# A change to a kernel

A Trainium2 kernel in raw Bass. Each change is traced through the code before it is run; then its result is given, and at the end why.

## The inputs

From the reference program:

~~~python
D_MODEL = 1024
BATCH = 1
SEQ = 128
DEPTH = 2
DEC_BATCH = 1
DEC_SEQ = 512
PAST_LEN = 128
GRID_W = 64
HY_W = D_MODEL // 2
HY_BANDS = 16
HY_FEAT = 1 + 2 * HY_BANDS
HY_HIDDEN = 64
SHORT_CONV = 3
SSM_W = D_MODEL // 2
SSM_HEAD_DIM = 64
SSM_HEADS = SSM_W // SSM_HEAD_DIM
SSM_GROUPS = 2
SSM_STATE = 64
SSM_CHUNK = 128
XBC_W = SSM_W + 2 * SSM_GROUPS * SSM_STATE
N_HEADS = 8
KV_HEADS = 2
HEAD_DIM = 64
Q_PER_KV = N_HEADS // KV_HEADS
ATT_W = N_HEADS * HEAD_DIM
KV_W = KV_HEADS * HEAD_DIM
WINDOW = 128
ATT_BLOCK = 128
BAND = ATT_BLOCK + 2 * WINDOW
ROPE_BASE = 10000.0
N_BRANCH = 3
FFN_HIDDEN = ((8 * D_MODEL + 3 * 256 - 1) // (3 * 256)) * 256
SPLIT_SIZES = (3 * HY_W, SSM_W, XBC_W, 2 * SSM_HEADS, ATT_W, KV_W, KV_W, N_BRANCH * D_MODEL)
SPLIT_IDX = tuple(int(s) for s in np.cumsum(SPLIT_SIZES)[:-1])
N_IN = sum(SPLIT_SIZES)
EPS = 1e-6
kernel_name = 'hybrid_dit_prefix_hyena_ssd_swa_step'
F32 = jnp.float32
~~~

The reference program's inputs, by name, type and shape:

~~~text
x_prompt: float32 [1, 128, 1024]
x_sample: float32 [1, 512, 1024]
c: float32 [1, 1024]
cache_k: float32 [1, 2, 128, 2, 64]
cache_v: float32 [1, 2, 128, 2, 64]
state_ssm: float32 [1, 2, 2, 8, 64, 64]
c_ctx: float32 [1024]
ada_w: float32 [2, 1024, 6144]
ada_b: float32 [2, 6144]
norm_mix_pre: float32 [2, 1024]
norm_mix_post: float32 [2, 1024]
norm_ffn_pre: float32 [2, 1024]
norm_ffn_post: float32 [2, 1024]
w_in: float32 [2, 1024, 6672]
hy_conv_w: float32 [2, 3, 1536]
hy_conv_b: float32 [2, 1536]
hy_w1: float32 [2, 33, 64]
hy_b1: float32 [2, 64]
hy_freq1: float32 [2, 64]
hy_w2: float32 [2, 64, 64]
hy_b2: float32 [2, 64]
hy_freq2: float32 [2, 64]
hy_w3: float32 [2, 64, 2048]
hy_decay: float32 [2, 2048]
hy_bias: float32 [2, 2, 512]
ssm_conv_w: float32 [2, 3, 768]
ssm_conv_b: float32 [2, 768]
ssm_a_log: float32 [2, 2, 8]
ssm_dt_bias: float32 [2, 2, 8]
ssm_d: float32 [2, 2, 8]
ssm_norm: float32 [2, 512]
attn_sink: float32 [2, 8]
hy_proj: float32 [2, 512, 1024]
ssm_proj: float32 [2, 512, 1024]
attn_proj: float32 [2, 512, 1024]
w_out: float32 [2, 1024, 1024]
ffn_w_gate: float32 [2, 1024, 2816]
ffn_w_up: float32 [2, 1024, 2816]
ffn_w_down: float32 [2, 2816, 1024]
~~~

## The kernel

This version passes the check below. Parts that the changes do not touch are left out, as marked.

~~~python
from contextlib import ExitStack
import numpy as np
import concourse.bass as bass
from concourse import mybir
ALU = mybir.AluOpType
ACT = mybir.ActivationFunctionType
F32 = mybir.dt.float32
F32R = mybir.dt.float32r
P = 128
D = 1024
DEPTH = 2
LP, LS = 128, 512
T = LP + LS
NT = T // P
# ... lines 15 to 43 left out
for _n, _w in (("ident", P), ("ones", P), ("eps", 1), ("pick", 2), ("t_le_i", P), ("t_ge_i", P), ("t_gt_j", P), ("t_lt_j", P), ("rotate", P), ("gather", 16),
               ("cos", LS), ("sin", LS), ("mask", 512), ("mask_first", 384), ("dft_c_p", P), ("dft_s_p", P),
# ... lines 46 to 56 left out
def constant_tables():
    c = np.zeros((P, N_CONST + N_DFT), np.float64)
    def put(name, a):
        at, w = CONST[name]
# ... lines 61 to 69 left out
    rot = np.zeros((P, P))
    for m in range(P):
        if m % 32 < 16:
            rot[m + 16, m] = -1.0
        else:
            rot[m - 16, m] = 1.0
    put("rotate", rot)
# ... lines 77 to 84 left out
    put("sin", np.sin(ang))
    before = np.where(f >= p, 0.0, NEG)
    after = np.where(f <= p, 0.0, NEG)
# ... lines 88 to 90 left out
    i = np.arange(LP)
    angle = np.pi * np.outer(i, i + 0.5) / LP
    for kind, wave in (("c", np.cos(angle)), ("s", np.sin(angle))):
        put(f"dft_{kind}_p", wave)
        put(f"dft_{kind}_p_t", wave.T / LP)
    u, token = np.arange(LH), np.arange(LS).reshape(P, 4).T.reshape(-1)
    angle = np.pi * np.outer(u[:P] + 0.5, token) / LS
    for kind, wave in (("cos_", np.cos(angle)), ("sin_", np.sin(angle))):
# ... lines 99 to 101 left out
    for parity, name in enumerate(("even", "odd")):
        angle = np.pi * np.outer(bins + 0.5, np.concatenate([token[P * parity:P * (parity + 1)], token[P * (parity + 2):P * (parity + 3)]])) / LS
        for kind, wave in (("cos_", np.cos(angle)), ("sin_", np.sin(angle))):
            put(kind + name + "_t", wave.reshape(2, P, LH).transpose(1, 0, 2) / LS)
    t = np.concatenate([np.arange(LP) / LP, latents_by_residue(np.arange(LS) / LS)])
# ... lines 107 to 110 left out
def filter_features():
    t = np.concatenate([np.arange(LP) / LP, latents_by_residue(np.arange(LS) / LS)])
    ang = 2.0 * np.pi * t[None] * np.arange(1, BANDS + 1)[:, None]
    return np.concatenate([t[None], np.cos(ang), np.sin(ang)]).astype(np.float32)
# ... lines 115 to 138 left out
def build(nc, A, O, known):
    tiles = ExitStack()
    with tiles:
# ... lines 142 to 146 left out
        def K(name, a=0, b=None, rows=P):
            at, w = CONST[name]
            if at >= N_CONST:
                return residual[0:rows, at - N_CONST + a:at - N_CONST + (w if b is None else b)]
            return const[0:rows, at + a:at + (w if b is None else b)]
# ... lines 152 to 176 left out
        DFT_AT = 20760
        arena, arena_parts = sb_and_parts("arena", DFT_AT + KD * T + 2 * 512)
        ps = tiles.enter_context(nc.psum_tensor("ps", [P, 4 * 1024], F32))
        tensor_done, vector_done = sem("tensor_done"), sem("vector_done")
# ... lines 181 to 189 left out
        Tn, Vc, Sc, Gp = (Steps(known.get(e, {})) for e in "TVSG")
        def slot(s):
            return ps[:, 1024 * s:1024 * s + 1024]
# ... lines 193 to 196 left out
        def token_tiles(s):
            return ps[:, 1024 * s + 384:1024 * s + 1024]
# ... lines 199 to 204 left out
    return {"T": Tn.named, "V": Vc.named, "S": Sc.named, "G": Gp.named}
def programs(nc, A, O, env):
    K, tiled, xT, hT, ring, pcols, bcols, modTs = (
        env[n] for n in ("K", "tiled", "xT", "hT", "ring", "pcols", "bcols", "modTs"))
    scale_pres, gain_posts, condT, dt_bias, neg_a = (
        env[n] for n in ("scale_pres", "gain_posts", "condT", "dt_bias", "neg_a"))
    dskip2, dskip, sinks, arena, slot, tokens = (env[n] for n in ("dskip2", "dskip", "sinks", "arena", "slot", "tokens"))
    tensor_done, vector_done, scalar_done, pool_done = (env[n] for n in ("tensor_done", "vector_done", "scalar_done", "pool_done"))
    weights_in, hidden_in, ada_in, dft_in = (env[n] for n in ("weights_in", "hidden_in", "ada_in", "dft_in"))
    normed_parts, ring_parts, arena_parts, token_tiles, DFT_AT = (
        env[n] for n in ("normed_parts", "ring_parts", "arena_parts", "token_tiles", "DFT_AT"))
# ... lines 216 to 223 left out
    Tn, Vc, Sc, Gp = (env[n] for n in ("Tn", "Vc", "Sc", "Gp"))
# ... lines 225 to 235 left out
    xbc = tiled(arena, 2560, 6)
    BT, CT = xbc[:, 4, :], xbc[:, 5, :]
    x_tok = arena[:, 6400:6400 + NT * 512].rearrange("p (c n) -> p c n", c=NT)
    B_tok = arena[:, 8960:8960 + T].rearrange("p (c n) -> p c n", c=NT)
    at = 8960 + T
# ... lines 241 to 249 left out
    xdt = [[arena[:, at:at + 512], arena[:, at + 512:at + 1024]],
# ... lines 251 to 266 left out
    xskip = xbc[:, 0:4, :]
# ... lines 268 to 270 left out
    x2T = tiled(arena, 2560, 4)
# ... lines 272 to 287 left out
    hyY = tiled(arena, 5120, 4)
    U_c, U_s = (resid[:, N_DFT + 512 * i:N_DFT + 512 * (i + 1)] for i in range(2))
    T_c, T_s = (arena[:, DFT_AT + KD * T + 512 * i:DFT_AT + KD * T + 512 * (i + 1)] for i in range(2))
    K_sums = {"cos": (T_c, T_s), "sin": (U_c, U_s)}
    U_sums = {"cos": (conv_raw[0][:, 0:512], conv_raw[1][:, 0:512]), "sin": (rstd_buf[:, 0:512], lnvar_buf[:, 0:512])}
    prod_a, prod_b = arena[:, 17920:18432], arena[:, 18432:18944]
    hb_tmp = [[arena[:, 14720:15232], arena[:, 15232:15744]], [prod_a, prod_b]]
    attY = tiled(arena, 2560, 4)
    qT = [act[0], act[1], arena[:, 18944:18944 + T], arena[:, 19584:19584 + T]]
    kT = arena[:, 18200:18200 + T]
    v_att = arena[:, 10880:10880 + T].rearrange("p (c n) -> p c n", c=NT)
    k_rows = arena[:, 11520:11520 + P]
    kc_rows = arena[:, 20248:20248 + P]
# ... lines 301 to 313 stand in the diff
    y_lo = [tiled(arena_parts, a, 4) for a in (5120, 0, 2560)]
    hi_a = [arena_parts[:, 16000 + T * i:16000 + T * (i + 1)] for i in range(4)]
    hi_b = [arena_parts[:, a:a + T] for a in (18560, 19200, 19840, DFT_AT + KD * T)]
    y_hi = [hi_a, hi_b, hi_a]
    m_lo = tiled(arena_parts, 7680, 8)
    m_hi = [arena_parts[:, a + T * i:a + T * (i + 1)] for a in (5120, 0) for i in range(4)]
    mix = tiled(arena, DFT_AT, 8)
    A_WIDTH = [T * nf for _, nf in FPARTS]
# ... lines 322 to 336 left out
    def layer_blocks(l):
# ... lines 338 to 351 left out
        for j in range(3):
            w_in_block(("xbc", j), "parts", IN_XBC + QT * P * j)
# ... lines 354 to 391 left out
    index = {blk[0]: n for n, blk in enumerate(blocks)}
# ... lines 393 to 427 left out
    def weights(pe, *key):
        landed(pe, index[key])
        return raw_view(index[key])
# ... lines 431 to 467 left out
    def tile_raw(l, kind, o):
        key = (l, kind, o // QT)
        return index[key], raw_view(index[key])[:, :, P * (o % QT):P * (o % QT) + P]
# ... lines 471 to 481 left out
    def take(pe, *name, reuse=None):
        key = Tn.key(*name[1:])
        s = order[0] if reuse is None else [u and u[1] for u in uses].index(reuse)
        if uses[s]:
            engine, old = uses[s]
            if engine == "V":
                pe.wait_ge(vector_done, Vc.at(old))
            else:
                pe.wait_ge(scalar_done, Sc.at(old))
        uses[s] = name[0], key
        order.remove(s)
        order.append(s)
        Tn.named[("slot",) + key] = s
        return s
    def w_used_of(key):
        Tn.mark("used", index[key])
    def w_used(*name):
        w_used_of((Tn.layer,) + name)
    def used(*name):
        return Tn.known.get(("slot",) + Tn.key(*name), 0)
# ... lines 502 to 508 left out
    def dense_half(pe, dst, w, at, rhs, half, after=None):
# ... lines 510 to 557 left out
        Sc(sc.activation(lnvar, tokens(s), ACT.Ln, scale=1.0 / width, bias=K("eps")).then_inc(scalar_done, 1), "ln", name)
        sc.wait_ge(scalar_done, Sc["ln", name])
        Sc(sc.activation(rstd, lnvar, ACT.Exp, scale=-0.5).then_inc(scalar_done, 1), "rstd", name)
# ... lines 561 to 567 left out
    SPANS = (((0, LP, 0), (LP, T // 2, 1)), ((T // 2, T, 1),))
# ... lines 569 to 687 left out
    def rows_evicted(sc, owner, j):
        sc.wait_ge(tensor_done, Tn["mrow", owner, j])
        n = ada_order.index((owner, j))
# ... lines 691 to 741 left out
    def ada_columns(pe, owner, j):
        pe.wait_ge(scalar_done, Sc["mrow", owner, j])
        s = take(pe, "V", "mcol", owner, j)
        rows = mod_rows[ada_order.index((owner, j)) % 2]
# ... lines 746 to 749 left out
    def seam_columns(pe, owner, j):
        pe.wait_ge(scalar_done, Sc["mrow", owner, j + 1])
        s = take(pe, "V", "mcol", owner, j + 1)
        for i in range(2):
            rows = mod_rows[ada_order.index((owner, j + i)) % 2]
# ... lines 755 to 759 left out
    def opening_tensor(pe, q):
# ... lines 761 to 768 left out
        for half in range(2):
# ... lines 770 to 774 left out
            slots = [take(pe, "S", "seam", q, "first", half, reuse=turned),
                     take(pe, "SV"[i], "seam", q, "second", half, reuse=summed)]
# ... lines 777 to 784 left out
    UNITS = [(b, t) for b in range(NT) for t in range(4)]
# ... lines 786 to 789 left out
    with nc.Block() as block:
        @block.tensor
        def _(pe):
            def rows_turned(pe, owner):
                pe.wait_ge(rows_in, 160 * (owner + 1))
                s = take(pe, "V", "pcol", owner)
# ... lines 796 to 804 left out
            def first_columns(j):
                pe.wait_ge(scalar_done, Sc["mrow", "first", j])
                s = take(pe, "V", "mcol", "first", j)
# ... lines 808 to 813 left out
            for k in range(KD):
                s = take(pe, "V", "xT", k)
                for n in range(NT):
                    m = pe.transpose(token_tiles(s)[:, n * P:(n + 1) * P], xrows[:, n, k * P:(k + 1) * P], K("ident"))
                Tn(m.then_inc(tensor_done, 1), "xT", k)
            pe.wait_ge(scalar_done, Sc["cond"])
            s = take(pe, "V", "cond")
# ... lines 821 to 833 left out
            for l in range(DEPTH):
                at_layer(l)
                def hidden(n, lhs, rhs):
                    s = take(pe, "V", "arg", n)
# ... lines 838 to 854 left out
                for o in range(6):
                    if o == 1:
                        s = take(pe, "V", "dt_tok")
# ... lines 858 to 861 left out
                    if o % QT == 0:
                        w = weight_parts(pe, "xbc", o // QT)
                    s = take(pe, "V", "conv", "xbc", o)
                    Tn(dense_parts(pe, s, w, o % QT, h1).then_inc(tensor_done, 1), "conv", "xbc", o)
                    if o % QT == QT - 1:
                        w_used("xbc", o // QT)
# ... lines 868 to 871 left out
                s = take(pe, "V", "H0")
# ... lines 873 to 875 left out
                pe.wait_ge(vector_done, Vc["dA"])
                s = take(pe, "S", "decays")
                for r, tri in enumerate(("t_gt_j", "t_lt_j")):
                    pe.matmul(slot(s)[:, 40 * r:40 * r + 40].rearrange("p (c h) -> p c h", c=NT), K(tri),
                              dA[:, :, 8 * r:8 * r + 8], start=True, stop=True)
                dAg = dA.rearrange("p c (r g h) -> p c r g h", r=2, g=2)
                for g in range(2):
                    for r in range(2):
# ... lines 884 to 892 stand in the diff
                def decay_sums(c, r):
                    pe.wait_ge(pool_done, Gp["dA_tri", c, r])
                    s = take(pe, "S", "seg", c, r)
                    for half in range(2):
                        m = pe.matmul(slot(s)[:, 512 * half:512 * half + 512], K(("t_gt_j", "t_lt_j")[r]),
                                      dA_tri[:, r, 512 * half:512 * half + 512], start=True, stop=True)
                    Tn(m.then_inc(tensor_done, 1), "seg", c, r)
                    if c >= 1:
                        s = take(pe, "S", "acc", c, r)
                        for g in range(2):
                            m = pe.matmul(slot(s)[64 * g:64 * g + 64, 0:512], K("ones", 0, 64),
                                          dA_tri[:, r, 512 * g:512 * g + 512], start=True, stop=True)
                        Tn(m.then_inc(tensor_done, 1), "acc", c, r)
                def scores_of(c):
                    s = take(pe, "V", "G", c)
                    for g in range(2):
# ... lines 909 to 914 stand in the diff
                for i, (c, r) in enumerate(CHAIN):
                    if i % 2:
                        ada_rows(pe, l, IN_CHAIN[i // 2])
                    elif i:
                        ada_columns(pe, l, IN_CHAIN[i // 2 - 1])
                    pe.wait_ge(vector_done, Vc["xw", c, r])
                    s = take(pe, "V", "state", c, r)
                    for g in range(2):
# ... lines 923 to 926 left out
                s = take(pe, "V", "end_rows")
# ... lines 928 to 932 left out
                def outputs(c):
                    pe.wait_ge(vector_done, Vc["S", c, 1])
                    s = take(pe, "V", "y", c)
                    for pair in range(2):
                        four = [(g, 2 * pair + e, slot(s)[64 * e:64 * e + 64, 512 * g + 128 * pair:512 * g + 128 * pair + 128])
                                for g in range(2) for e in range(2)]
                        for r in range(2):
                            for g, hh, dst in four:
                                h = 4 * g + hh
                                m = pe.matmul(dst, xdt[c % 2][r][:, 64 * h:64 * h + 64],
# ... lines 943 to 956 left out
                def filter_tile(i, c):
                    pe.wait_ge(w3_in, 64 * (l + 1))
                    pe.wait_ge(scalar_done, Sc["hid", 2])
                    s = take(pe, "V", "filt", i, c)
# ... lines 961 to 980 left out
                def filter_transform(i):
                    for kind, rhs in (("cos", fsum[i]), ("sin", fdif[i])):
                        s = take(pe, "S", "K", i, kind)
                        waved(s, 0, kind, rhs, 2)
                        Tn(waved(s, 512, kind, rhs, 1, 3).then_inc(tensor_done, 1), "K", i, kind)
                    s = take(pe, "V", "K", i, "first")
                    waved(s, 0, "cos", fsum[i], 0)
                    Tn(waved(s, 512, "sin", fdif[i], 0).then_inc(tensor_done, 1), "K", i, "first")
                    s = take(pe, "S", "K", i, "rest")
                    waved(s, 0, "cos", fdif[i], 1, -3)
                    Tn(waved(s, 512, "sin", fsum[i], 1, -3).then_inc(tensor_done, 1), "K", i, "rest")
                def transform(name, i, rhs):
                    for kind in ("cos", "sin"):
                        for half, reader in ((1, "S"), (0, "V")):
# ... lines 995 to 998 left out
                def product_ready(i):
                    pe.wait_ge(vector_done, Vc["Y", i, 1])
                def hy_project(o):
                    pe.wait_ge(vector_done, Vc["tile lo", "hy", o])
                    s = take(pe, "V", "conv", "hy", o)
# ... lines 1004 to 1006 left out
                def turn(b, o):
# ... lines 1008 to 1010 left out
                    by_residue = raw[:, LP:T].rearrange("p (n four) -> p four n", four=4)
                    for c in range(NT):
                        src = raw[:, 0:LP] if c == 0 else by_residue[:, c - 1, :]
                        m = pe.transpose(token_tiles(s)[:, c * P:(c + 1) * P], src, K("ident"))
# ... lines 1015 to 1027 left out
                edges("U", 0, v_tok, v_tok, "V")
# ... lines 1029 to 1034 left out
                def input_tokens(c):
                    if c == 0:
                        pe.wait_ge(vector_done, Vc["Y", 0, "p"])
                    elif c == 1:
                        product_ready(0)
                    s = take(pe, "V", "z1", c, reuse=(l, "q", 0) if c == 1 else None)
# ... lines 1041 to 1043 left out
                    else:
                        parity, j = (c - 1) % 2, (c - 1) // 2
                        for a in range(2):
                            at = LH * a + P * j
                            pe.matmul(slot(s)[:, 0:512], K(INVERSE[parity][0], at, at + P), Yr[0][:, 1 + parity + 2 * a, :],
                                      start=a == 0, stop=False)
                            m = pe.matmul(slot(s)[:, 0:512], K(INVERSE[parity][1], at, at + P), Ys[0][:, 1 + parity + 2 * a, :],
# ... lines 1051 to 1060 left out
                edges("U", 1, x1_tok, x1_tok, "V")
                filter_transform(1)
                transform("U", 1, x1_tok)
                def turned_pairs(o):
                    s = take(pe, "V", "rot", o)
                    pe.wait_ge(scalar_done, Sc["q", o])
                    src = qT[o] if o < 4 else kT
                    Tn(pe.matmul(slot(s)[:, 0:512], K("rotate"), src[:, LP:T], start=True, stop=True)
                       .then_inc(tensor_done, 1), "rot", o)
                def scores(n):
                    b, t = UNITS[n]
                    s = take(pe, "V", "max", n)
                    for g in range(2):
                        q = qT[t][64 * g:64 * g + 64, b * P:(b + 1) * P]
                        if b == 0:
                            m = pe.matmul(slot(s)[:, 512 * g:512 * g + 128], q, kT[64 * g:64 * g + 64, 0:P], start=True, stop=True)
                        else:
                            lo, hi = max(1, b - 1), min(NT, b + 2)
                            pe.matmul(slot(s)[:, 512 * g:512 * g + 128], q, kcT[64 * g:64 * g + 64, :], start=True, stop=True)
                            m = pe.matmul(slot(s)[:, 512 * g + 128:512 * g + 128 + (hi - lo) * P], q,
                                          kT[64 * g:64 * g + 64, lo * P:hi * P], start=True, stop=True)
                    Tn(m.then_inc(tensor_done, 1), "scores", n)
# ... lines 1083 to 1089 left out
                turned_pairs(0)
                product_ready(1)
                for o in range(4):
                    if o:
                        turned_pairs(o)
                    s = take(pe, "V", "hyY", o)
                    oc = slice(o * P, (o + 1) * P)
                    pe.matmul(token_tiles(s)[:, 0:LP], Yr[1][:, 0, oc], K("dft_c_p_t"), start=True, stop=False)
                    pe.matmul(token_tiles(s)[:, 0:LP], Ys[1][:, 0, oc], K("dft_s_p_t"), start=False, stop=True)
                    for parity in range(2):
                        dst = token_tiles(s)[:, LP + LH * parity:LP + LH * (parity + 1)]
                        for a in range(2):
                            q = 1 + parity + 2 * a
# ... lines 1103 to 1111 stand in the diff
                    m = pe.transpose(token_tiles(s)[:, c * P:(c + 1) * P], vT[:, c * P:(c + 1) * P], K("ident"))
                Tn(m.then_inc(tensor_done, 1), "v")
                pe.wait_ge(cache_in, 32 * (l + 1))
                s = take(pe, "S", "kcT")
                pe.transpose(slot(s)[:, 0:P], kc_rows, K("ident"))
                Tn(pe.transpose(slot(s)[:, 512:640], kT[:, 0:P], K("ident")).then_inc(tensor_done, 1), "kcT")
                def turn_probs(n):
                    b, t = UNITS[n]
                    pe.wait_ge(vector_done, Vc["probs", n])
                    s = take(pe, "S", "PT", n)
                    for g in range(2):
                        for j in range(n_keys(b)):
                            m = pe.transpose(slot(s)[:, 512 * g + 128 * j:512 * g + 128 * (j + 1)],
                                             S_sb[n % 3][:, g, 128 * j:128 * (j + 1)], K("ident"))
                    Tn(m.then_inc(tensor_done, 1), "PT", n)
                def values(n):
                    b, t = UNITS[n]
                    pe.wait_ge(scalar_done, Sc["PT", n])
                    s = take(pe, "V", "att", n)
                    kt = key_tiles(b)
                    for j, c in enumerate(kt):
                        v = v_ctx if c < 0 else v_att[:, c, :]
                        for g in range(2):
# ... lines 1135 to 1145 stand in the diff
                    if n >= 3:
                        values(n - 3)
                for b in range(3):
                    for oq in range(4):
                        w = weight_parts(pe, "gate", oq, b)
                        for o in range(QT):
                            s = take(pe, "S", "gate", oq, b, o)
                            Tn(dense_parts(pe, s, w, o, h2).then_inc(tensor_done, 1), "gate", oq, b, o)
                        w_used("gate", oq, b)
                        w = weight_parts(pe, "proj", oq, b)
                        for o in range(QT):
                            s = take(pe, "V", "proj", oq, b, o)
# ... lines 1158 to 1169 left out
                for i, (f0, nf) in enumerate(FPARTS):
# ... lines 1171 to 1184 left out
                    if i < LAST:
                        for o in range(KD):
                            if o % QT == 0:
                                w = weight_parts(pe, "down", i, o // QT)
                            s = take(pe, "V" if i else "S", "down", i, o)
# ... lines 1190 to 1203 left out
        def _(dve):
# ... lines 1205 to 1209 left out
            def modulation(owner, lo, n, *name):
# ... lines 1211 to 1213 left out
                got = slot(used("mcol", *name))[:, 0:2 * n].rearrange("p (n c) -> p n c", c=2)
                Vc(dve.tensor_tensor(modTs[owner][:, lo:lo + n, :], got, b, ALU.add).then_inc(vector_done, 1), "mcol", *name)
# ... lines 1216 to 1234 left out
            for k in range(KD):
                dve.wait_ge(tensor_done, Tn["xT", k])
                Vc(dve.tensor_copy(xT[:, k, :], token_tiles(used("xT", k))).then_inc(vector_done, 1), "xT", k)
# ... lines 1238 to 1249 left out
            for l in range(DEPTH):
                at_layer(l)
                pcol, bcol, modT = pcols[l], bcols[l], modTs[l]
                opening_vector(dve, 2 * l - 1, [split_index("xbc", 0)], (lambda: seam_modulation(2 * l - 1)) if l else None)
# ... lines 1254 to 1286 left out
                split_lo(dve, split_index("xbc", 1))
                def conv(kind, o, dst, name):
                    dve.wait_ge(tensor_done, Tn["conv", kind, o])
                    src = tokens(used("conv", kind, o))
                    n = {"xbc": 6, "hy": 12}[kind]
                    tag = {"xbc": "ssm", "hy": "hy"}[kind]
# ... lines 1293 to 1297 left out
                    for lo, hi in ((0, LP), (LP, T)):
# ... lines 1299 to 1334 left out
                for o in range(6):
                    if o % QT == 0:
                        if o == QT:
                            split_lo(dve, split_index("xbc", o // QT) + 1)
# ... lines 1339 to 1341 left out
                    conv("xbc", o, xbc[:, o, :], ("conv4", "xbc", o))
# ... lines 1343 to 1351 left out
                for c in range(NT):
                    dve.wait_ge(tensor_done, Tn["x_tok", c])
                    s = used("x_tok", c)
                    Vc(dve.tensor_copy(x_tok[:, c, :], slot(s)[:, 0:512]).then_inc(vector_done, 1))
                    Vc(dve.tensor_copy(B_tok[:, c, :], slot(s)[:, 512:640]).then_inc(vector_done, 1), "x_tok", c)
                def heads(x):
                    return x.rearrange("p (h n) -> p h n", h=HEADS)
                def dt_of(c, r):
                    return dts[:, c, 8 * r:8 * r + 8].unsqueeze(2).broadcast_to([P, HEADS, HD])
                def masked_scores(c):
                    dve.wait_ge(tensor_done, Tn["G", c])
                    s = used("G", c)
                    for r, tri in enumerate(("t_le_i", "t_ge_i")):
# ... lines 1365 to 1375 stand in the diff
                        if c:
                            cb = CT[:, c * P:(c + 1) * P].unsqueeze(1).broadcast_to([P, 4, P])
                            d = C_dec[c % 2][:, r, :].rearrange("p (h n) -> p h n", h=4)
                            Vc(dve.tensor_tensor(d, d, cb, ALU.mult).then_inc(vector_done, 1))
                        dve.wait_ge(vector_done, Vc["G", c])
                        ev = E_seg[c % 2][:, r, :].rearrange("p (g h n) -> p g h n", g=2, h=4)
                        Vc(dve.tensor_tensor(ev, ev, G_tri[c % 2][:, r].unsqueeze(2).broadcast_to([P, 2, 4, P]), ALU.mult)
                           .then_inc(vector_done, 1), "S", c, r)
# ... lines 1384 to 1386 left out
                def weighted(i):
                    c, r = CHAIN[i]
                    xwi = heads(xw[i % 2])
                    weight = w_end[:, r, c, :].unsqueeze(2).broadcast_to([P, HEADS, HD])
                    Vc(dve.tensor_tensor(xwi, heads(x_tok[:, c, :]), weight, ALU.mult).then_inc(vector_done, 1), "xw", c, r)
                weighted(0)
                masked_scores(0)
                for i, (c, r) in enumerate(CHAIN):
                    if i and i % 2 == 0:
# ... lines 1396 to 1401 stand in the diff
                        Vc(dve.tensor_copy(H_end[:, r, :], got).then_inc(vector_done, 1), "state", c, r)
                        continue
                    to = c + 1 if r == 0 else c - 1
                    dec = chunk_decay[:, c, r, :].unsqueeze(2).broadcast_to([P, 4, 64])
                    Vc(dve.tensor_tensor(H[:, r, to - 1, :].rearrange("p (h n) -> p h n", h=4),
                                         H[:, r, c - 1, :].rearrange("p (h n) -> p h n", h=4), dec, ALU.mult)
                       .then_inc(vector_done, 1))
                    dve.wait_ge(vector_done, Vc.count)
                    Vc(dve.tensor_tensor(H[:, r, to - 1, :], H[:, r, to - 1, :], got, ALU.add)
# ... lines 1411 to 1414 left out
                def outputs(c):
                    dve.wait_ge(tensor_done, Tn["y", c])
                    if c == 0:
                        dve.wait_ge(scalar_done, Sc["xskip"])
                    yv = xskip.rearrange("p (g o) n -> p g o n", g=2)[:, :, :, c * P:(c + 1) * P]
                    got = slot(used("y", c)).rearrange("p (g o n) -> p g o n", g=2, o=4)[:, :, 0:2, :]
                    Vc(dve.tensor_tensor(yv, yv, got, ALU.add)
                       .then_inc(vector_done, 1), "y", c)
# ... lines 1423 to 1428 stand in the diff
                dve.wait_ge(vector_done, Vc.count)
                for o in range(4):
                    Vc(dve.tensor_tensor(zg[:, o, :], zg[:, o, :], xskip[:, o, :], ALU.mult).then_inc(vector_done, 1), "yz", o)
                for o in range(2, 4):
                    tile_lo(dve, l, "hy", o)
                def ssm_normed():
                    dve.wait_ge(scalar_done, Sc["rstd", "ssm"])
                    for o in range(4):
# ... lines 1437 to 1455 left out
                def spectrum(i):
# ... lines 1457 to 1467 left out
                    def first_sums(dst, kind, total, rest):
                        dve.wait_ge(tensor_done, Tn["U", i, kind, 0])
                        dve.wait_ge(scalar_done, Sc["U", i, kind, 1])
                        got = slot(used("U", i, kind, 0))
                        op(dst[:, 1, :], got[:, 0:512], dst[:, 2, :], ALU.add)
                        op(dst[:, 3, :], got[:, 0:512], dst[:, 2, :], ALU.subtract)
                        op(total, got[:, 512:1024], dst[:, 4, :], ALU.add)
                        op(rest, got[:, 512:1024], dst[:, 4, :], ALU.subtract, "U", i, kind, 0)
# ... lines 1476 to 1479 left out
                    complex_product(Yr[i][:, 0, :], Ys[i][:, 0, :], ur, us, Kr[i][:, 0, :], Ks[i][:, 0, :], "Y", i, "p")
                    Vc.mark("U", i, "p")
                    dve.wait_ge(tensor_done, Tn["K", i, "first"])
                    dve.wait_ge(scalar_done, Sc["K", i, "sin"])
                    first = slot(used("K", i, "first"))
                    for n, dst in enumerate((Kr[i], Ks[i])):
                        got = first[:, 512 * n:512 * n + 512]
                        op(dst[:, 1, :], got, dst[:, 2, :], ALU.add)
                        op(dst[:, 3, :], got, dst[:, 2, :], ALU.subtract, "K", i, "first")
                    for dst, kind in ((Yr[i], "cos"), (Ys[i], "sin")):
                        first_sums(dst, kind, *U_sums[kind])
                    (cos_total, cos_rest), (sin_total, sin_rest) = U_sums["cos"], U_sums["sin"]
# ... lines 1492 to 1505 left out
                    for a in range(2):
# ... lines 1507 to 1509 left out
                        if (i, a) == (0, 1):
                            conv("hy", 9, x2T[:, 1, :], ("conv4", "hy", 9))
# ... lines 1512 to 1518 left out
                        op(Ys[i][:, g - 1, :], ys, ys_mirror, ALU.subtract, "Y", i, a)
                        if (i, a) == (0, 0):
                            conv("hy", 8, x2T[:, 0, :], ("conv4", "hy", 8))
# ... lines 1522 to 1537 left out
                conv("hy", 10, x2T[:, 2, :], ("conv4", "hy", 10))
                input_tokens(0)
                conv("hy", 11, x2T[:, 3, :], ("conv4", "hy", 11))
                for c in range(1, NT):
                    input_tokens(c)
                    filter_tile(1, c - 1)
                    if c == 2:
                        tile_lo(dve, l, "q", 1)
                filter_tile(1, NT - 1)
                for o in range(2, 4):
                    tile_lo(dve, l, "q", o)
# ... lines 1549 to 1574 stand in the diff
                    b, _ = UNITS[n]
                    w = n_keys(b) * P
                    mask = K("mask_first") if b == 1 else K("mask")
                    dve.wait_ge(tensor_done, Tn["scores", n])
                    if n >= 3:
                        dve.wait_ge(tensor_done, Tn["PT", n - 3])
                    for g in range(2):
                        Vc(dve.tensor_tensor_reduce(out=S_sb[n % 3][:, g, 0:w], in0=slot(used("max", n))[:, 512 * g:512 * g + w],
                                                    in1=mask[:, 0:w], scale=-HD ** -0.5, scalar=sink_of(n, g), op0=ALU.add,
                                                    op1=ALU.min, accum_out=stat[:, n, g:g + 1]).then_inc(vector_done, 1), "max", n)
                def softmax_scale(n):
                    b, _ = UNITS[n]
                    w = n_keys(b) * P
                    dve.wait_ge(scalar_done, Sc["exp", n])
                    Vc(dve.reciprocal(stat[:, n, 4:6], stat[:, n, 2:4]).then_inc(vector_done, 1))
                    dve.wait_ge(vector_done, Vc.count)
                    for g in range(2):
                        Vc(dve.tensor_scalar(S_sb[n % 3][:, g, 0:w], S_sb[n % 3][:, g, 0:w], stat[:, n, 4 + g:5 + g], None, ALU.mult)
                           .then_inc(vector_done, 1), "probs", n)
                def attended(n):
# ... lines 1595 to 1605 stand in the diff
                        softmax_scale(n - 1)
                    if n >= 3:
                        attended(n - 3)
                i = 0
                def merged_low(oq):
                    for m in range(QT * oq, QT * (oq + 1)):
                        dve.wait_ge(scalar_done, Sc["m_hi", m])
                        Vc(dve.tensor_tensor(m_lo[:, m, :], merged[:, m, :], m_hi[m].bitcast(F32), ALU.subtract)
                           .then_inc(vector_done, 1), "m_lo", m)
                def branch_low(b):
                    for k in range(4):
                        y = (hyY, ssmY, attY)[b][:, k, :]
# ... lines 1618 to 1622 left out
                for b in range(3):
                    for oq in range(4):
                        split_lo(dve, split_index("gate", oq, b) + 1)
                        split_lo(dve, split_index("proj", oq, b) + 1)
                        for o in range(QT):
# ... lines 1628 to 1637 left out
                            if g == 0:
                                dve.wait_ge(scalar_done, Sc["PT", len(UNITS) - 1])
# ... lines 1640 to 1738 left out
        def _(sc):
# ... lines 1740 to 1757 left out
            for l in range(DEPTH):
                at_layer(l)
                opening_scalar(sc, 2 * l - 1, [split_index("xbc", 0)])
# ... lines 1761 to 1774 left out
                split_hi(sc, split_index("xbc", 1))
                for o in range(6):
                    if o == QT:
                        split_hi(sc, split_index("xbc", o // QT) + 1)
# ... lines 1779 to 1781 left out
                    sc.wait_ge(vector_done, Vc["conv4", "xbc", o])
                    Sc(sc.activation(xbc[:, o, :], xbc[:, o, :], ACT.Silu).then_inc(scalar_done, 1), "xbc", o)
# ... lines 1784 to 1802 left out
                sc.wait_ge(tensor_done, Tn["x_tok", NT - 1])
# ... lines 1804 to 1831 left out
                def conv_first(o):
# ... lines 1833 to 1836 left out
                    dst = conv_raw[o % 2] if o < 8 else x2T[:, o - 8, :]
# ... lines 1838 to 1855 left out
                def filter_spectrum(i):
                    two_kept(Kr[i][:, 0, :], Ks[i][:, 0, :], "K", i, "p")
                    two_kept(Kr[i][:, 2, :], K_sums["cos"][0], "K", i, "cos")
                    two_kept(Ks[i][:, 2, :], K_sums["sin"][0], "K", i, "sin")
                    two_kept(K_sums["cos"][1], K_sums["sin"][1], "K", i, "rest")
# ... lines 1861 to 1863 left out
                def input_spectrum(i):
                    two_kept(Yr[i][:, 2, :], Yr[i][:, 4, :], "U", i, "cos", 1)
                    two_kept(Ys[i][:, 2, :], Ys[i][:, 4, :], "U", i, "sin", 1)
                def exps(n):
                    b, _ = UNITS[n]
                    w = n_keys(b) * P
                    sc.wait_ge(vector_done, Vc["max", n])
                    sc.wait_ge(pool_done, Gp["sink", n])
                    for g in range(2):
                        with_sink = S_sb[n % 3][:, g, 0:w + 1]
                        Sc(sc.activation(with_sink, with_sink, ACT.Exp, scale=-1.0, bias=stat[:, n, g:g + 1],
                                         accum_out=stat[:, n, 2 + g:3 + g]).then_inc(scalar_done, 1), "exp", n)
                for b in range(2):
                    for o in range(4):
# ... lines 1878 to 1888 left out
                        Sc(sc.copy(dst, token_tiles(used("turn", b, o)).rearrange("p (c n) -> p c n", c=NT)).then_inc(scalar_done, 1), "turn", b, o)
# ... lines 1890 to 1897 left out
                sc.wait_ge(vector_done, Vc["Y", 0, 0])
# ... lines 1899 to 1901 left out
                sc.wait_ge(vector_done, Vc["Y", 0, 1])
# ... lines 1903 to 1910 left out
                filter_spectrum(1)
                input_spectrum(1)
                sc.wait_ge(vector_done, Vc["U", 1, "bins"])
                for o in range(2, 4):
                    q_kept(o)
                split_hi(sc, split_index("gate", 0, 0))
                sc.wait_ge(tensor_done, Tn["vT"])
                Sc(sc.copy(vT, tokens(used("vT"))).then_inc(scalar_done, 1), "vT")
# ... lines 1919 to 1924 stand in the diff
                s = used("kcT")
                Sc(sc.copy(k_rows, slot(s)[:, 512:640]).then_inc(scalar_done, 1), "k_rows")
                Sc(sc.copy(kcT, slot(s)[:, 0:P]).then_inc(scalar_done, 1), "kcT")
                def probs_turned(n):
                    b, _ = UNITS[n]
                    w = n_keys(b) * P
                    sc.wait_ge(tensor_done, Tn["PT", n])
                    if n >= 3:
# ... lines 1933 to 1939 stand in the diff
                        probs_turned(n - 2)
                def merged_high(oq):
                    for m in range(QT * oq, QT * (oq + 1)):
                        sc.wait_ge(pool_done, Gp["merged", m, 2])
                        Sc(sc.copy(m_hi[m], merged[:, m, :]).then_inc(scalar_done, 1), "m_hi", m)
                def branch_high(b):
                    if b == 0:
                        sc.wait_ge(vector_done, Vc["probs", len(UNITS) - 1])
                        sc.wait_ge(tensor_done, Tn["att", len(UNITS) - 1])
                    if b == 2:
                        sc.wait_ge(tensor_done, Tn["proj", 3, 0, 1])
                        sc.wait_ge(vector_done, Vc["att", len(UNITS) - 1])
                    for k in range(4):
                        Sc(sc.copy(y_hi[b][k], (hyY, ssmY, attY)[b][:, k, :]).then_inc(scalar_done, 1), "y_hi", b, k)
# ... lines 1954 to 2055 left out
        def _(pool):
            for l in range(DEPTH):
# ... lines 2058 to 2061 left out
                pool.wait_ge(tensor_done, Tn["conv", "xbc", 5])
# ... lines 2063 to 2072 left out
                (cos_total, cos_rest), (sin_total, sin_rest) = K_sums["cos"], K_sums["sin"]
# ... lines 2074 to 2081 left out
                    pool.wait_ge(pool_done, Gp.count)
                    op(Ks[i][:, 1, :], Ks[i][:, 1, :], sin_total, ALU.add)
                    pool.wait_ge(scalar_done, Sc["K", i, "rest"])
                    op(Kr[i][:, 4, :], Kr[i][:, 3, :], sin_rest, ALU.subtract)
                    op(Ks[i][:, 4, :], Ks[i][:, 3, :], cos_rest, ALU.add)
                    pool.wait_ge(pool_done, Gp.count)
                    op(Kr[i][:, 3, :], Kr[i][:, 3, :], sin_rest, ALU.add)
                    op(Ks[i][:, 3, :], cos_rest, Ks[i][:, 3, :], ALU.subtract, "K", i)
# ... lines 2090 to 2096 stand in the diff
                i = 0
                for b in (1, 2):
                    for oq in range(4):
                        for o in range(QT):
                            m = QT * oq + o
                            pool.wait_ge(vector_done, Vc["proj", oq, b, o])
                            if b == 2:
                                pool.wait_ge(pool_done, Gp["merged", m, 1])
# ... lines 2105 to 2122 left out
        def _(sp):
# ... lines 2124 to 2145 left out
            first_block = [index[l, "z", 0] for l in range(DEPTH)] + [len(blocks)]
# ... lines 2147 to 2156 left out
            for l in range(DEPTH):
# ... lines 2158 to 2169 left out
                def beside(name):
                    if name == ("xbc", 0):
# ... lines 2172 to 2204 left out
                    elif name == ("proj", 0, 0):
                        sp.wait_ge(tensor_done, Tn["hyY", 3])
# ... lines 2207 to 2210 left out
                for n, (key, kind, k, cols, src) in enumerate(blocks):
# ... lines 2212 to 2217 left out
                    elif n - RAW in split_blocks:
                        sp.wait_ge(vector_done, Vc["part", split_blocks.index(n - RAW)])
# ... lines 2220 to 2222 left out
                        sp.wait_ge(tensor_done, Tn["used", n - RAW])
# ... lines 2224 to 2253 left out
OUTPUTS = [("y_prompt", (1, LP, D)), ("y_sample", (1, LS, D)), ("new_k", (1, DEPTH, LP, KV, HD)),
           ("new_v", (1, DEPTH, LP, KV, HD)), ("new_ssm", (1, DEPTH, 2, HEADS, HD, 64))]
# ... lines 2256 to 2272 left out
~~~

## The check

Each version is built for the chip and then run in the instruction-level simulator with its race detector on. The run must end, and the outputs must be finite and agree with the reference within bounds. A version can fail by a data race, a semaphore race, a deadlock, NaN or inf, wrong values, a read of memory that it has not written, or a refusal by the build. The simulator fills memory that was never written with NaN and refuses most reads of bytes that still belong to an earlier tile.

## Change 1, to the kernel above

~~~diff
--- before.py
+++ after.py
@@ -301,13 +301,13 @@
     kcT = arena[:, 11776:11776 + P]
     v_ctx = arena[:, 20376:20376 + P]
     S_W = 4 * P + 4
-    S_sb = [arena[:, 12032 + 2 * S_W * i:12032 + 2 * S_W * (i + 1)].rearrange("p (g n) -> p g n", g=2) for i in range(3)]
+    S_sb = [arena[:, 7680 + 2 * S_W * i:7680 + 2 * S_W * (i + 1)].rearrange("p (g n) -> p g n", g=2) for i in range(3)]
     PT_AT = 12032 + 6 * S_W
     PT_sb = [arena[:, PT_AT + 1024 * i:PT_AT + 1024 * (i + 1)].rearrange("p (g n) -> p g n", g=2) for i in range(3)]
     vT = rstd_buf[:, :]
     rot_tmp = [T_c, T_s]
     Y_parts = [[((U_c, U_s), (T_c, T_s)), ((Kr[i][:, 1, :], Ks[i][:, 1, :]), (Kr[i][:, 2, :], Ks[i][:, 2, :]))] for i in range(2)]
-    stat = arena[:, 9344:9344 + 120].rearrange("p (n c) -> p n c", c=6)
+    stat = arena[:, 12032:12032 + 120].rearrange("p (n c) -> p n c", c=6)
     merged = tiled(arena, 7680, 8)
     place = [arena[:, 12800 + T * i:12800 + T * (i + 1)] for i in range(5)]
     sig, part = place[0:3], place[3:5]
@@ -884,9 +884,9 @@
                         m = pe.matmul(slot(s)[64 * g:64 * g + 64, 512 + 20 * r:532 + 20 * r].rearrange("p (c h) -> p c h", c=NT),
                                       K("ones", 0, 64), dAg[:, :, r, g, :], start=True, stop=True)
                 Tn(m.then_inc(tensor_done, 1), "decays")
-                pe.wait_ge(scalar_done, Sc["xbc", 5])
+                pe.wait_ge(scalar_done, Sc["xbc", 4])
                 for c in range(NT):
-                    s = take(pe, "V", "x_tok", c)
+                    s = take(pe, "V", "x_tok", c, reuse=(l, "x_tok", c - 3) if c >= 3 else None)
                     for o in range(5):
                         m = pe.transpose(slot(s)[:, 128 * o:128 * (o + 1)], xbc[:, o, c * P:(c + 1) * P], K("ident"))
                     Tn(m.then_inc(tensor_done, 1), "x_tok", c)
@@ -909,6 +909,7 @@
                         m = pe.matmul(slot(s)[:, 512 * g:512 * g + 128], BT[64 * g:64 * g + 64, c * P:(c + 1) * P],
                                       CT[64 * g:64 * g + 64, c * P:(c + 1) * P], start=True, stop=True)
                     Tn(m.then_inc(tensor_done, 1), "G", c)
+                pe.wait_ge(scalar_done, Sc["xbc", 5])
                 scores_of(0)
                 for r in range(2):
                     decay_sums(0, r)
@@ -1103,9 +1104,10 @@
                             pe.matmul(dst, Yr[1][:, q, oc], K(INVERSE[parity][0], LH * a, LH * (a + 1)), start=a == 0, stop=False)
                             m = pe.matmul(dst, Ys[1][:, q, oc], K(INVERSE[parity][1], LH * a, LH * (a + 1)), start=False, stop=a == 1)
                     Tn(m.then_inc(tensor_done, 1), "hyY", o)
-                scores(0)
-                turned_pairs(4)
-                scores(1)
+                    if o == 0:
+                        turned_pairs(4)
+                    else:
+                        scores(o - 1)
                 s = take(pe, "S", "v")
                 pe.wait_ge(scalar_done, Sc["vT"])
                 for c in range(NT):
@@ -1135,11 +1137,11 @@
                             m = pe.matmul(slot(s)[64 * g:64 * g + 64, 0:128], v[:, 64 * g:64 * g + 64],
                                           PT_sb[n % 3][:, g, 128 * j:128 * (j + 1)], start=j == 0, stop=j == len(kt) - 1)
                     Tn(m.then_inc(tensor_done, 1), "att", n)
-                for n in range(len(UNITS) + 3):
+                for n in range(2, len(UNITS) + 3):
                     if n == 4:
                         pe.wait_ge(vector_done, Vc["rope", 4])
                         pe.wait_ge(scalar_done, Sc["kcT"])
-                    if 2 <= n < len(UNITS):
+                    if 3 <= n < len(UNITS):
                         scores(n)
                     if 2 <= n < len(UNITS) + 2:
                         turn_probs(n - 2)
@@ -1365,11 +1367,11 @@
                         got = slot(s).rearrange("p (g n) -> p g n", g=2)[:, :, 0:P]
                         Vc(dve.tensor_tensor(G_tri[c % 2][:, r], got, K(tri).unsqueeze(1).broadcast_to([P, 2, P]), ALU.mult)
                            .then_inc(vector_done, 1), "G", c)
-                    for r in range(2):
-                        if c >= 2:
-                            dve.wait_ge(tensor_done, Tn["y", c - 2])
-                        Vc(dve.tensor_tensor(heads(xdt[c % 2][r]), heads(x_tok[:, c, :]), dt_of(c, r), ALU.mult)
-                           .then_inc(vector_done, 1))
+                def scaled_inputs(c, r):
+                    if c >= 2:
+                        dve.wait_ge(tensor_done, Tn["y", c - 2])
+                    Vc(dve.tensor_tensor(heads(xdt[c % 2][r]), heads(x_tok[:, c, :]), dt_of(c, r), ALU.mult)
+                       .then_inc(vector_done, 1))
                 def decayed_scores(c):
                     for r in range(2):
                         dve.wait_ge(scalar_done, Sc["acc" if c else "seg", c, r])
@@ -1396,6 +1398,8 @@
                         later_modulation(l, IN_CHAIN[i // 2 - 1])
                     if i + 1 < len(CHAIN):
                         weighted(i + 1)
+                    if i in (3, 5):
+                        scaled_inputs(0, i // 4)
                     dve.wait_ge(tensor_done, Tn["state", c, r])
                     got = slot(used("state", c, r))[:, 0:256]
                     if c == 0:
@@ -1423,6 +1427,8 @@
                 decayed_scores(0)
                 for c in range(1, NT):
                     masked_scores(c)
+                    for r in range(2):
+                        scaled_inputs(c, r)
                     decayed_scores(c)
                     outputs(c - 1)
                 outputs(NT - 1)
@@ -1549,26 +1555,18 @@
                 split_lo(dve, split_index("kv"))
                 spectrum(1)
                 split_lo(dve, split_index("gate", 0, 0))
+                ROPES = (0, 4, 1, 2, 3)
                 def rope(o):
                     x = (qT[o] if o < 4 else kT)[:, LP:T]
                     dve.wait_ge(tensor_done, Tn["rot", o])
-                    if o >= 2:
-                        dve.wait_ge(vector_done, Vc["rope", o - 2])
-                    Vc(dve.tensor_tensor(rot_tmp[o % 2], slot(used("rot", o))[:, 0:512], K("sin"), ALU.mult)
+                    at = ROPES.index(o)
+                    if at >= 2:
+                        dve.wait_ge(vector_done, Vc["rope", ROPES[at - 2]])
+                    Vc(dve.tensor_tensor(rot_tmp[at % 2], slot(used("rot", o))[:, 0:512], K("sin"), ALU.mult)
                        .then_inc(vector_done, 1), "rot", o)
                     Vc(dve.tensor_tensor(x, x, K("cos"), ALU.mult).then_inc(vector_done, 1))
                     dve.wait_ge(vector_done, Vc.count)
-                    Vc(dve.tensor_tensor(x, x, rot_tmp[o % 2], ALU.add).then_inc(vector_done, 1), "rope", o)
-                dve.wait_ge(vector_done, Vc["Y", 1, 1])
-                for o in range(4):
-                    rope(o)
-                    dve.wait_ge(tensor_done, Tn["hyY", o])
-                    got = token_tiles(used("hyY", o))
-                    Vc(dve.tensor_tensor(hyY[:, o, 0:LP], x2T[:, o, 0:LP], got[:, 0:LP], ALU.mult).then_inc(vector_done, 1))
-                    by_parity = lambda t: t[:, o, LP:T].rearrange("p (n two parity) -> p parity two n", two=2, parity=2)
-                    Vc(dve.tensor_tensor(by_parity(hyY), by_parity(x2T),
-                                         got[:, LP:T].rearrange("p (parity two n) -> p parity two n", parity=2, two=2), ALU.mult)
-                       .then_inc(vector_done, 1), "hyY", o)
+                    Vc(dve.tensor_tensor(x, x, rot_tmp[at % 2], ALU.add).then_inc(vector_done, 1), "rope", o)
                 def sink_of(n, g):
                     return sinks[:, 4 * g + UNITS[n][1]:4 * g + UNITS[n][1] + 1]
                 def softmax_max(n):
@@ -1595,11 +1593,23 @@
                     b, t = UNITS[n]
                     dve.wait_ge(tensor_done, Tn["att", n])
                     Vc(dve.tensor_copy(attY[:, t, b * P:(b + 1) * P], slot(used("att", n))[:, 0:P]).then_inc(vector_done, 1), "att", n)
-                softmax_max(0)
-                rope(4)
-                softmax_max(1)
-                softmax_scale(0)
-                for n in range(2, len(UNITS) + 3):
+                dve.wait_ge(vector_done, Vc["Y", 1, 1])
+                for o in range(4):
+                    rope(o)
+                    dve.wait_ge(tensor_done, Tn["hyY", o])
+                    got = token_tiles(used("hyY", o))
+                    Vc(dve.tensor_tensor(hyY[:, o, 0:LP], x2T[:, o, 0:LP], got[:, 0:LP], ALU.mult).then_inc(vector_done, 1))
+                    by_parity = lambda t: t[:, o, LP:T].rearrange("p (n two parity) -> p parity two n", two=2, parity=2)
+                    Vc(dve.tensor_tensor(by_parity(hyY), by_parity(x2T),
+                                         got[:, LP:T].rearrange("p (parity two n) -> p parity two n", parity=2, two=2), ALU.mult)
+                       .then_inc(vector_done, 1), "hyY", o)
+                    if o == 0:
+                        rope(4)
+                    else:
+                        softmax_max(o - 1)
+                    if o >= 2:
+                        softmax_scale(o - 2)
+                for n in range(3, len(UNITS) + 3):
                     if n < len(UNITS):
                         softmax_max(n)
                     if n <= len(UNITS):
@@ -1919,6 +1929,7 @@
                 sc.wait_ge(vector_done, Vc["Y", 1, 1])
                 q_kept(4)
                 exps(0)
+                exps(1)
                 sc.wait_ge(tensor_done, Tn["v"])
                 Sc(sc.copy(v_att.rearrange("p c n -> p (c n)"), token_tiles(used("v"))).then_inc(scalar_done, 1), "v")
                 sc.wait_ge(tensor_done, Tn["kcT"])
@@ -1933,7 +1944,7 @@
                         sc.wait_ge(tensor_done, Tn["att", n - 3])
                     src = slot(used("PT", n)).rearrange("p (g n) -> p g n", g=2)
                     Sc(sc.copy(PT_sb[n % 3][:, :, 0:w], src[:, :, 0:w]).then_inc(scalar_done, 1), "PT", n)
-                for n in range(1, len(UNITS) + 2):
+                for n in range(2, len(UNITS) + 2):
                     if n < len(UNITS):
                         exps(n)
                     if n >= 2:
@@ -2090,7 +2101,7 @@
                 for n, (b, t) in enumerate(UNITS):
                     w = n_keys(b) * P
                     if n == 0:
-                        pool.wait_ge(vector_done, Vc["hyY", 3])
+                        pool.wait_ge(vector_done, Vc["Y", 1, 1])
                     elif n >= 3:
                         pool.wait_ge(tensor_done, Tn["PT", n - 3])
                     Gp(pool.tensor_copy(S_sb[n % 3][:, :, w:w + 1], sinks[:, t:t + 5:4].unsqueeze(2)).then_inc(pool_done, 1), "sink", n)
~~~

### Trace

1. Inventory, in diff order.
   - Layout: `S_sb` base 12032 to 7680; `stat` 9344 to 12032.
   - PE, SSM: the x_tok gate goes from `Sc["xbc", 5]` to `["xbc", 4]`; x_tok 3 and 4 reuse the slots of x_tok 0 and 1; the `["xbc", 5]` wait moves before `scores_of(0)`.
   - PE, attention: rot 4 follows hyY 0; scores 0, 1, 2 follow hyY 1, 2, 3; the unit loop starts at 2 and its scores at 3.
   - DVE, SSM: the `xdt` products become `scaled_inputs`, chunk 0 at chain trips 3 and 5.
   - DVE, attention: rope order 0, 4, 1, 2, 3; `rot_tmp` indexed by position; softmax 0 to 2 enter the hyY loop; the unit loop starts at 3.
   - ACT: `exps(1)` goes before the v copy; loop from 2.
   - Pool: the first sink write waits `Vc["Y", 1, 1]`, not `["hyY", 3]`.

2. Extents. `S_W` = 516, so the three buffers are 7680–8712, 8712–9744 and 9744–10776. `v_att` starts at 10880 and `hyY` ends at 5120 + 2560 = 7680. `stat` takes 12032–12152; `kcT` ends at 11904, and `PT_AT` stays 12032 + 3096 = 15128. Nothing printed in the attention set overlaps.

3. Are x_tok's sources written? The transposes read `xbc[:, o, ...]` for o = 0..4. ACT increments o = 0..5 in order, so the count of `["xbc", 4]` covers all five. Index 5 is `CT`, first read on PE by `scores_of(0)`, directly after the moved wait. DVE reads `CT` only for c ≥ 1, behind `Sc["acc", c, r]`, a later ACT count than xbc 5.

4. Slots there. Call conv 5, H0, decays and x0 slots A, B, C, D; x1 gets A and x2 gets B. x3 asks for key `(l, "x_tok", 0)`, still held by D, and waits `Vc["x_tok", 0]`; x4 gets A behind x1. The order is then C, B, D, A: G 0 takes C and waits ACT's decays reader; seg 0 takes B and D; the first state takes A. Could ACT wait on x_tok 4 before reading decays, in a cycle? x4 no longer waits on decays at all, so this edge is weaker than before. DVE finds slots through `used(...)`, so the permutation reaches readers. Later `reuse=` calls go by key, and recency after four fresh takes is by age as before.

5. `scaled_inputs`. Trip 3 gives 3 // 4 = 0 and trip 5 gives 5 // 4 = 1, so both r of `xdt[0]` are written, if CHAIN has at least six entries. Its definition is not printed, but five chunks and two directions suggest at least six. The call stands before the `continue`. The PE reader is `outputs(0)`, behind `Vc["S", 0, 1]`, incremented by `decayed_scores(0)` after the chain. `x_tok` is still intact, since chunks 1 to 4 read it later. For c ≥ 2 the wait on `Tn["y", c - 2]` travels with the function and stands between the same neighbours.

6. PE slots in the hyY loop: rot0 A, hyY0 B, rot4 C, rot1 D, hyY1 A, max0 B, rot2 C, hyY2 D, max1 A, rot3 B, hyY3 C, max2 D, v A, kcT B, PT0 C, max3 D, PT1 A, att0 B. DVE runs rope0, hyY0, rope4, rope1, hyY1, max0, rope2, hyY2, max1, scale0, rope3, hyY3, max2, scale1. Each take waits on a DVE read that needs only earlier PE work; rot3 waits max0, for example.

7. Do the DVE and ACT waits close a cycle? scale0 needs exp 0, which needs max0, sink 0 and ACT past `q_kept(4)`. scale1 needs exp 1, issued before ACT waits on v. v's slot waits max1, already behind DVE. Then ACT does v, kcT, exps(2), PT0; PE's PT0 needs probs 0; DVE's max3 needs PT0 and scores 3. Unit 3 proceeds with scale2, then attended(0) after PE's values(0), which needs ACT's PT0 copy. The tail has scale up to n = 20 and attended(19) at n = 22. No cycle appears.

8. `rot_tmp`: positions 0..4 use T_c, T_s, T_c, T_s, T_c; position 2 waits rope 0, 3 waits rope 4, 4 waits rope 1. Each buffer's last read is covered.

9. The weak-looking point: PE's wait at n == 4 is still `Vc["rope", 4]`, and rope 4 is now second. Scores 5, 6, 7 read roped `qT[1..3]`. Is rope 3 ordered before them? At n = 3 `scores(3)` takes slot D and waits `Vc["max", 2]`, issued after rope 3. `turn_probs(1)`, also before scores 4, waits `Vc["probs", 1]`, later still. The stale wait is harmless. Scores 0 to 3 are b = 0 and read only columns 0:P, which rope never touches; their q copies are covered by `Sc["q", o]` in rot 0, 4, 1, 2 and 3.

10. S_sb traffic. Sink writes column w, DVE writes 0:w, and `exps` waits both. Unit 3 on buffer 0 waits PT 0 on DVE and on Pool. `stat` goes from DVE to ACT and back behind max and exp.

11. Early writes against Hyena. Max 0 now writes 7680 onwards and `stat` at 12032 while PE still reads `Yr[1]`, `Ys[1]` for hyY 2 and 3. Their addresses are left out. After `Vc["Y", 1, 1]` the K and U operands are consumed, so only those two matter. x2T, hyY and ssmY (whose low part is at 0) fill 0–7680. The four 2560-wide spectra plausibly fill 7680–17920, below `prod_a`. `hb_tmp[1]` avoids 14720–15744 while `hb_tmp[0]` uses it, and the old sink write at 12032–15128 waited on hyY 3; both fit Y at 12800–17920. The printed lines show no conflict but do not prove its absence.

12. Late overlap: `merged` 7680–12800 covers S_sb and stat. DVE has `dve.wait_ge(scalar_done, Sc["PT", len(UNITS) - 1])` under `g == 0`; the last PT copy follows PE's last S_sb read. The stat readers finish before probs 19, which PT 19 needs. attY over x2T begins with attended(0), after hyY 3 on DVE.

13. Forecast: no printed line yields a fault. The riskiest access is PE's read of roped `qT[1..3]`, closed by the slot wait on `Vc["max", 2]` and by `Vc["probs", 1]`. The remaining doubt is the unseen address of `Yr[1]` and `Ys[1]`, which would give a data race. A pass is expected.

Verdict before the run: it passes the check (chance of passing: 82 in 100).

### Result

The version passed the check. It also gave the right result on a Trainium2 chip.

## Why change 1 passed

A near version deadlocked:

~~~text
DeadlockException: Deadlock detected!
simulate(): machine quiescent with 29 timeline(s) still parked — deadlock:
  core 0 I-17847: parked on SemWait { wait: SyncWait { sync_type: semaphore, id: 101, ant_name: Some("vector_done"), wait_mode: sem_ge_imm, wait_value: Some(453), wait_reg: None }, receive_overhead_ns: 7 }
  core 0 I-20899: parked on SemWait { wait: SyncWait { sync_type: semaphore, id: 101, ant_name: Some("vector_done"), wait_mode: sem_ge_imm, wait_value: Some(450), wait_reg: None }, receive_overhead_ns: 4 }
[cut]
~~~

From that version to this one:

~~~diff
--- before.py
+++ after.py
@@ -1556,14 +1556,16 @@
                 spectrum(1)
                 split_lo(dve, split_index("gate", 0, 0))
+                ROPES = (0, 4, 1, 2, 3)
                 def rope(o):
                     x = (qT[o] if o < 4 else kT)[:, LP:T]
                     dve.wait_ge(tensor_done, Tn["rot", o])
-                    if o >= 2:
-                        dve.wait_ge(vector_done, Vc["rope", o - 2])
-                    Vc(dve.tensor_tensor(rot_tmp[o % 2], slot(used("rot", o))[:, 0:512], K("sin"), ALU.mult)
+                    at = ROPES.index(o)
+                    if at >= 2:
+                        dve.wait_ge(vector_done, Vc["rope", ROPES[at - 2]])
+                    Vc(dve.tensor_tensor(rot_tmp[at % 2], slot(used("rot", o))[:, 0:512], K("sin"), ALU.mult)
                        .then_inc(vector_done, 1), "rot", o)
                     Vc(dve.tensor_tensor(x, x, K("cos"), ALU.mult).then_inc(vector_done, 1))
                     dve.wait_ge(vector_done, Vc.count)
-                    Vc(dve.tensor_tensor(x, x, rot_tmp[o % 2], ALU.add).then_inc(vector_done, 1), "rope", o)
+                    Vc(dve.tensor_tensor(x, x, rot_tmp[at % 2], ALU.add).then_inc(vector_done, 1), "rope", o)
                 def sink_of(n, g):
                     return sinks[:, 4 * g + UNITS[n][1]:4 * g + UNITS[n][1] + 1]
~~~

The easiest place to break was DVE's own rope order. `rope(4)` now runs straight after `rope(0)` and hyY 0, ahead of ropes 1, 2 and 3.

The near version kept `if o >= 2: dve.wait_ge(vector_done, Vc["rope", o - 2])`. At o = 4 that waits for rope 2, which the same queue issues only later, so DVE parks and everything behind it follows. The rule comes from the code: a queue must not wait for its own later increment.

The printed lines of the message name no engines, but their numbers fit. After `softmax_max(0)`, `rope(2)` comes next and makes three increments, so `Vc["rope", 2]` is `Vc["max", 0]` plus 3. The two printed wait values are 453 and 450. Likely 453 is DVE in `rope(4)`, and 450 is ACT in `exps(0)`, waiting for `Vc["max", 0]`.

This version indexes by position: `ROPES = (0, 4, 1, 2, 3)`, `at = ROPES.index(o)`, `Vc["rope", ROPES[at - 2]]`. Rope 4 has at = 1 and waits for no earlier rope. Ropes 1, 2 and 3 wait for ropes 0, 4 and 1, all already issued. `rot_tmp[at % 2]` alternates in the same order, so each wait also covers the last use of its buffer.

The trace in hindsight. The forecast was right. Step 8, with the DVE order in step 6, decided it: "position 2 waits rope 0, 3 waits rope 4, 4 waits rope 1", each earlier on the queue. Step 8 used this only for reuse of `rot_tmp`, and step 7 looked for cycles without the rope waits. The hazard the near version hit was therefore closed by facts on the page but not asked as a question.

One sentence is false: step 6 says that each take waits on a DVE read, but, among others, PT1 takes v's slot A and att0 takes kcT's slot B. Both were taken with `"S"`, so those two takes wait on ACT's copies. The verdict does not change, because these copies need, of PE's work, only what is earlier.

Step 5 inferred CHAIN's length, and step 11 guessed where `Yr[1]` and `Ys[1]` lie. The pass shows no simulator race there; the addresses stay unprinted. The chip's right result is a separate observation.

To carry over. When calls that wait on an earlier call by index are reordered on one queue, list the new order and check that every wait names a call already issued and that the buffer parity follows the same order.
